# A change to a kernel

A Trainium2 kernel in Tile for eight cores. Each change is traced through the code before it is run; then its result is given, and at the end why.

## The inputs

From the reference program:

~~~python
D_MODEL = 1024
BATCH = 1
SEQ = 128
DEPTH = 2
DEC_BATCH = 1
DEC_SEQ = 1024
PAST_LEN = 256
GRID_W = 64
N_MIXERS = 2
N_GLA_LAYERS = (DEPTH + N_MIXERS - 1) // N_MIXERS
N_FNET_LAYERS = DEPTH // N_MIXERS
GLA_HEADS = 4
GLA_QK = D_MODEL // 2
GLA_V = D_MODEL
GLA_DK = GLA_QK // GLA_HEADS
GLA_DV = GLA_V // GLA_HEADS
GATE_RANK = 16
GATE_TAU = 16.0
CHUNK = 64
GLA_IN = 2 * GLA_QK + 2 * GLA_V + 2 * GATE_RANK
FNET_GROUPS = 4
FNET_GW = D_MODEL // FNET_GROUPS
FFN_DIM = 2816
CONV_W = 3
EPS = 1e-6
kernel_name = "hybrid_gla_fnet_diffusion_step"
_drawn_inputs = setup_float32
def setup_float32(seed: int = 0) -> dict:
    key = jax.random.key(0)
    ks = jax.random.split(key, 24)
    f32 = jnp.float32
    nrm = lambda k, shape, s: jax.random.normal(k, shape, f32) * s
    D = D_MODEL
    return {
        'x_prompt': nrm(ks[0], (BATCH, SEQ, D), 1.0),
        'x_sample': nrm(ks[1], (DEC_BATCH, DEC_SEQ, D), 1.0),
        'state_gla': nrm(ks[2], (DEC_BATCH, N_GLA_LAYERS, 2, GLA_HEADS, GLA_DK, GLA_DV), 0.5),
        'c': nrm(ks[3], (DEC_BATCH, D), 1.0),
        'c_ctx': nrm(ks[4], (D,), 1.0),
        'norm_mix_g': 1.0 + nrm(ks[5], (DEPTH, D), 0.02),
        'norm_ffn_g': 1.0 + nrm(ks[6], (DEPTH, D), 0.02),
        'w_mod': nrm(ks[7], (DEPTH, D, 6 * D), 0.5 * D ** -0.5),
        'b_mod': nrm(ks[8], (DEPTH, 6 * D), 0.02),
        'gla_w_in': nrm(ks[9], (N_GLA_LAYERS, D, GLA_IN), D ** -0.5),
        'gla_w_g2': nrm(ks[10], (N_GLA_LAYERS, 2, GATE_RANK, GLA_QK), GATE_RANK ** -0.5),
        'gla_b_g': nrm(ks[11], (N_GLA_LAYERS, 2, GLA_QK), 0.1),
        'gla_norm_g': 1.0 + nrm(ks[12], (N_GLA_LAYERS, GLA_DV), 0.02),
        'gla_w_o': nrm(ks[13], (N_GLA_LAYERS, GLA_V, D), GLA_V ** -0.5),
        'fnet_w_in': nrm(ks[14], (N_FNET_LAYERS, D, D), D ** -0.5),
        'fnet_w_o': nrm(ks[15], (N_FNET_LAYERS, D, D), D ** -0.5),
        'ffn_w_up': nrm(ks[16], (DEPTH, D, 2 * FFN_DIM), D ** -0.5),
        'ffn_conv_w': nrm(ks[17], (DEPTH, CONV_W, FFN_DIM), CONV_W ** -0.5),
        'ffn_conv_b': nrm(ks[18], (DEPTH, FFN_DIM), 0.02),
        'ffn_w_down': nrm(ks[19], (DEPTH, FFN_DIM, D), FFN_DIM ** -0.5),
        'final_norm_g': 1.0 + nrm(ks[20], (D,), 0.02),
    }
def setup_float32(seed=0):
    import zlib
    import numpy as np
    out = dict(_drawn_inputs(seed))
    spreads = {}
    factors = {'state_gla': 8.0,
     'norm_ffn_g': 7.225,
     'gla_norm_g': 8.0,
     'ffn_conv_b': 8.0,
     'final_norm_g': 2.946}
    for name, (base, spread) in spreads.items():
        noise = np.random.default_rng([zlib.crc32(name.encode()), seed]).standard_normal(out[name].shape)
        drawn = base * np.exp(spread * noise) if base else spread * noise
        out[name] = __import__('jax').numpy.asarray(drawn.astype(out[name].dtype))
    for name, factor in factors.items():
        out[name] = (out[name] * factor).astype(out[name].dtype)
    return out
def setup_inputs():
    return {k: jnp.asarray(v).astype(jnp.bfloat16) for k, v in setup_float32(0).items()}
~~~

## The kernel

This version passes the check below. Parts that the changes do not touch are left out, as marked.

~~~python
import numpy as np
import ml_dtypes
from concourse import bass, mybir
BF = mybir.dt.bfloat16
F32 = mybir.dt.float32
OP = mybir.AluOpType
AF = mybir.ActivationFunctionType
AX = mybir.AxisListType
ALL = [list(range(8))]
C8 = ("core_a", "core_b", "hbm")
T = 144
FB = [(0, 128), (128, 128), (256, 96)]
def input_shard_spec():
    return {
        "x_prompt": (None, C8, None),
        "x_sample": (None, C8, None),
        "state_gla": (None, None, None, ("core_a", "core_b"), None, "hbm"),
        "c": (None, C8),
        "c_ctx": (C8,),
        "w_mod": (None, C8, None),
        "ffn_conv_w": (None, None, C8),
        "ffn_conv_b": (None, C8),
        "ffn_w_down": (None, C8, None),
    }
# ... lines 25 to 31 left out
    sb = ((p[:, None] >= np.arange(16)[None, :]) & (p[:, None] < 16)).astype(np.float64)
# ... lines 33 to 50 left out
def kernel(tc, ins, outs):
    nc = tc.nc
    V, S, P, G = nc.vector, nc.scalar, nc.tensor, nc.gpsimd
    ET = mybir.EngineType
# ... lines 55 to 58 left out
    SYNC = mybir.DependencyInfo(mybir.DependencyClass.Sync, mybir.DependencyReason.DATA)
    with tc.sbuf_pool(name="sb", bufs=1) as sp, tc.psum_pool(name="ps", bufs=8) as pp, \
            tc.manual_schedule(engines={ET.PE, ET.Activation, ET.DVE, ET.SP}):
        def sb(shape, dt=BF, name=None, tag=None, bufs=1):
            return sp.tile(shape, dt, name=name, tag=tag or name, bufs=bufs)
        def ps(dt=F32):
            return pp.tile([128, 512 if dt == F32 else 1024], dt, name="ps", tag="ps")
        def ld(out, in_, eng=None, after=None):
            i = (eng or nc.sync).dma_start(out=out, in_=in_)
            if after is not None:
                tc.add_manual_dep(i.ins, after.ins.name, SYNC)
            return i
        chain = []
        st = {}
        def ldc(out, in_, n=3):
            i = ld(out, in_, after=chain[-n] if len(chain) >= n else None)
            chain.append(i)
            return i
        def coll(dst, src, pat, kind):
            with tc.collective(replica_groups=ALL, shared_outs=[dst], sems=1) as cc:
                (recv,) = cc.sems
                inc = cc.remote_dma_broadcast_einops(dst, src, remote_sem=recv, **{kind: pat})
                cc.wait_inc(recv, inc, acquire=[dst])
        def a2a(dst, src):
            coll(dst, src, "R p S f -> S p R f", "rearrange")
        def ag(dst, src):
            coll(dst, src, "R p f -> S p R f", "repeat")
        def TT(o, a, b, op):
            return V.tensor_tensor(o, a, b, op)
        NLE = "natural_log_exp_and_others"
        SIL = "silu_and_others"
# ... lines 90 to 96 left out
        wm0 = sb([128, 6144], BF, "wm0")
        wqk = sb([128, 8, 1056], BF, "wqk")
# ... lines 99 to 140 left out
        MOD = sb([128, 96, 2], F32, "MOD")
        BM = sb([128, 128], F32, "BM")
        BM2 = sb([128, 64], F32, "BM2")
        mp = sb([128, 96, 2], F32, "mp")
        mall = sb([128, 8, 112], F32, "mall")
        def mods_part(b0, b1, w, cs):
            p = ps()
            for b in range(b0, b1):
                P.matmul(p[:, (b - b0) * 2:(b - b0) * 2 + 2], w[:, (b % 48) * 128 - cs:(b % 48) * 128 + 128 - cs], sc[:], start=True, stop=True)
            return V.tensor_copy(mp[:, b0:b1, :].rearrange("p a b -> p (a b)"), p[:, 0:(b1 - b0) * 2])
        def mods_ag(b0, b1):
            n = (b1 - b0) * 2
            ag(mall[:, :, 0:n], mp[:, b0:b1, :].rearrange("p a b -> p (a b)"))
        def mods_sum(b0, b1):
            n = (b1 - b0) * 2
            mv = MOD[:, b0:b1, :].rearrange("p a b -> p (a b)")
            V.tensor_reduce(mv, mall[:, :, 0:n].rearrange("p r f -> p f r"), AX.X, OP.add)
            TT(MOD[:, b0:b1, :], MOD[:, b0:b1, :], BM[:, b0:b1].unsqueeze(2).to_broadcast([128, b1 - b0, 2]), OP.add)
# ... lines 159 to 183 left out
        S.activation(sqf[:, 0:1024], xl[:], AF.Square, accum_out=ssq[:, 0:1])
        V.scalar_tensor_tensor(xg0[:], xc[:], 1.0, xc[:], OP.mult, OP.mult, accum_out=ssq[0:16, 1:2])
        S.activation(rs0[:], ssq[:], AF.Ln, bias=epst[:], scale=1.0 / 1024)
        S.activation(rs0[:], rs0[:], AF.Exp, scale=-0.5)
        xnl = sb([128, 1024], BF, "xnl", tag="act", bufs=3)
        xnc = sb([16, 1024], BF, "xnc", tag="RS")
        V.tensor_scalar(xnl[:], xl[:], rs0[:, 0:1], None, OP.mult)
        V.tensor_scalar(xnc[:], xc[:], rs0[0:16, 1:2], None, OP.mult)
        pn0, pn1, pnc = ps(BF), ps(BF), ps(BF)
        for k in range(8):
# ... lines 194 to 201 left out
        def rstd_of(sqv, w, out, n=1024.0):
            p = ps()
            for k in range(8):
                P.matmul(p[:, 0:w], ones, sqv[:, k, :], start=(k == 0), stop=(k == 7))
            S.activation(out, p[:, 0:w], AF.Ln, bias=epst[:], scale=1.0 / n)
            S.activation(out, out, AF.Exp, scale=-0.5)
        def gain(l, j, goff):
            g = sb([128, 8, 2], F32, f"G{l}{j}")
            b0 = l * 48 + (j + 1) * 8
            V.scalar_tensor_tensor(g[:], MOD[:, b0:b0 + 8, :], 1.0, BM[:, goff:goff + 8].unsqueeze(2).to_broadcast([128, 8, 2]), OP.add, OP.mult)
            b1 = l * 48 + j * 8
            return g, MOD[:, b1:b1 + 8, :]
        mods_sum(0, 16)
        g, bb = gain(0, 0, 96)
        hT = sb([128, 8, T], BF, "h")
        for k in range(4):
            V.tensor_scalar(hT[:, k, 0:128], pn0[:, k * 128:(k + 1) * 128], g[:, k, 0:1], bb[:, k, 0:1], OP.mult, OP.add)
            S.activation(hT[:, 4 + k, 0:128], pn1[:, k * 128:(k + 1) * 128], AF.Identity, bias=bb[:, 4 + k, 0:1], scale=g[:, 4 + k, 0:1])
        hct = sb([128, 8, 16], F32, "hct", tag="Dc1")
        TT(hct[:], pnc[:, 0:128].rearrange("p (k t) -> p k t", k=8), g[:, :, 1:2].to_broadcast([128, 8, 16]), OP.mult)
        TT(hT[:, :, 128:144], hct[:], bb[:, :, 1:2].to_broadcast([128, 8, 16]), OP.add)
        def proj(w, c0, rhs, nb, evict, group=2, wd=T):
            for b in range(0, nb, group):
                p = ps()
                for i in range(group):
                    for k in range(8):
                        P.matmul(p[:, i * wd:(i + 1) * wd], w[:, k, c0 + (b + i) * 128:c0 + (b + i + 1) * 128], rhs(k), start=(k == 0), stop=(k == 7))
                evict(b, p)
        p = ps()
        for k in range(8):
            P.matmul(p[0:32, 0:T], wqk[:, k, 1024:1056], hT[:, k, :], start=(k == 0), stop=(k == 7))
        glr = sb([33, T], BF, "glr", tag="vrows")
        V.memset(glr[32:33, :], 1.0)
# ... lines 235 to 237 left out
        PP = sb([128, 2, 4 * T + 1], F32, "PP", tag="u")
        V.memset(PP[:, 0, 0:1], 0.0)
        V.memset(PP[:, 1, 0:1], 0.0)
        for z in range(2):
            for i0 in (0, 2):
                p = ps()
                for i in range(2):
                    s = z * 4 + i0 + i
                    P.matmul(p[:, i * T:(i + 1) * T], w2[:, s * 128:(s + 1) * 128], glr[:], start=True, stop=True)
                c0, c1 = (z * 4 + i0) * T, (z * 4 + i0 + 2) * T
                S.activation(gl_[:, c0:c1], p[:, 0:2 * T], AF.Abs)
                V.tensor_scalar(gm[:, c0:c1], p[:, 0:2 * T], 0.0, None, OP.min)
            zc = slice(z * 4 * T, (z + 1) * 4 * T)
            S.activation(gl_[:, zc], gl_[:, zc], AF.Exp, scale=-1.0)
            S.activation(gl_[:, zc], gl_[:, zc], AF.Ln, bias=1.0)
        qk = sb([128, 8, T], BF, "qk", tag="act", bufs=3)
        vT = G1[:, 0:1152].rearrange("p (a t) -> p a t", a=8)
        KS = G1[:, 1152:2176].rearrange("p (a t) -> p a t", a=8)
        kst = G1[:, 2176:3200].rearrange("p (a t) -> p a t", a=8)
        El = G1[:, 4224:5248].rearrange("p (a t) -> p a t", a=8)
        KSC = G1[:, 5248:5376].rearrange("p (a t) -> p a t", a=8)
        hk = lambda k: hT[:, k, :]
        f2 = lambda ap: ap.rearrange("p a t -> p (a t)")
        proj(wqk, 512, hk, 4, lambda b, p: S.copy(f2(qk[:, 4 + b:6 + b, :]), p[:, 0:2 * T]))
        DD1 = sb([128, 2, 8, 128], F32, "DD1", tag="HA")
        DD2 = sb([128, 2, 8, 128], F32, "DD2", tag="HB")
        D1, D2, Dd, Dl = DD1[:, 0], DD1[:, 1], DD2[:, 0], DD2[:, 1]
        Dc1 = sb([128, 8, 16], F32, "Dc1")
        Dc2 = sb([128, 8, 16], F32, "Dc2")
        dec = sb([128, 8, 2], F32, "dec")
        EAB = sb([128, 4, 8, 128], BF, "EAB", tag="yrB")
        E1, E2, Ep, Em = EAB[:, 0], EAB[:, 1], EAB[:, 2], EAB[:, 3]
        Ec1 = sb([128, 8, 16], BF, "Ec1")
        Ec2 = sb([128, 8, 16], BF, "Ec2")
        Ecd = sb([128, 8, 16], BF, "Ecd")
        QS = sb([128, 8, 128], BF, "QS", tag="act", bufs=3)
        W3 = sb([128, 3072], BF, "W3", tag="wd")
        QD, KD, XL = (W3[:, i * 1024:(i + 1) * 1024].rearrange("p (a t) -> p a t", a=8) for i in range(3))
        QC = sb([128, 8, 16], BF, "QC")
        KDC = sb([128, 8, 16], BF, "KDC")
        r16 = 1.0 / 16
        PSz = [PP[:, z, 0:576].rearrange("p (s t) -> p s t", t=T) for z in range(2)]
        PIz = [PP[:, z, 1:577].rearrange("p (s t) -> p s t", t=T) for z in range(2)]
        bc = lambda ap, n: ap.to_broadcast([128, 4, n])
        zsl = [slice(0, 4), slice(4, 8)]
        ql, kl = qk[:, 0:4, 0:128], qk[:, 4:8, 0:128]
        qc, kc = qk[:, 0:4, 128:144], qk[:, 4:8, 128:144]
        M_ = lambda o, a, b: TT(o, a, b, OP.mult)
        vt = sb([128, 1024], BF, "vt", tag="act", bufs=3)
        def vproj(b):
            p = ps()
            for i in range(2):
                for k in range(8):
                    P.matmul(p[:, i * T:(i + 1) * T], wv[:, k, (b + i) * 128:(b + i + 1) * 128], hT[:, k, :], start=(k == 0), stop=(k == 7))
            S.copy(f2(vT[:, b:2 + b, :]), p[:, 0:2 * T])
        def GD(z):
            zs, X, PS_, PI_ = zsl[z], (PIz if z == 0 else PSz)[z], PSz[z], PIz[z]
            GT = lambda o, a, b: G.tensor_tensor(o, a, b, OP.subtract)
            for i in range(2):
                GT(Dd[:, zs, 64 * i:64 * i + 64], X[:, :, 64 * i:64 * i + 64], bc(PI_[:, :, 64 * i + 31:64 * i + 32], 64))
            GT(Dl[:, zs, :], X[:, :, 0:128], bc(PI_[:, :, 63:64], 128))
            if z == 1:
                GT(D2[:, zs, :], X[:, :, 0:128], bc(PI_[:, :, 127:128], 128))
                GT(Dc2[:, zs, :], X[:, :, 128:144], bc(PI_[:, :, 143:144], 16))
            else:
                GT(D1[:, zs, :], X[:, :, 0:128], bc(PS_[:, :, 0:1], 128))
                GT(Dc1[:, zs, :], X[:, :, 128:144], bc(PS_[:, :, 128:129], 16))
        for z in range(2):
            zs, X, PS_, PI_ = zsl[z], (PIz if z == 0 else PSz)[z], PSz[z], PIz[z]
            zc = slice(z * 4 * T, (z + 1) * 4 * T)
            V.tensor_tensor_scan(PP[:, z, 1:577], gm[:, zc], gl_[:, zc], 0.0, OP.add, OP.subtract)
            if z == 0:
                TT(D2[:, zs, :], X[:, :, 0:128], bc(PI_[:, :, 127:128], 128), OP.subtract)
                TT(Dc2[:, zs, :], X[:, :, 128:144], bc(PI_[:, :, 143:144], 16), OP.subtract)
                vproj(0)
                S.activation(E2[:, zs, :], D2[:, zs, :], AF.Exp, scale=-r16)
                S.activation(Ec2[:, zs, :], Dc2[:, zs, :], AF.Exp, scale=-r16)
                GD(0)
                vproj(2)
                vproj(4)
            else:
                TT(D1[:, zs, :], X[:, :, 0:128], bc(PS_[:, :, 0:1], 128), OP.subtract)
                TT(Dc1[:, zs, :], X[:, :, 128:144], bc(PS_[:, :, 128:129], 16), OP.subtract)
                S.activation(E1[:, zs, :], D1[:, zs, :], AF.Exp, scale=r16)
                S.activation(Ec1[:, zs, :], Dc1[:, zs, :], AF.Exp, scale=r16)
                GD(1)
                vproj(6)
            TT(dec[:, zs, 0:1], PI_[:, :, 127:128], PS_[:, :, 0:1], OP.subtract)
            TT(dec[:, zs, 1:2], PI_[:, :, 143:144], PS_[:, :, 128:129], OP.subtract)
        S.activation(dec[:], dec[:], AF.Exp, scale=r16)
        M_(KS[:, 0:4, :], kl, E2[:, 0:4, :])
        M_(KSC[:, 0:4, :], kc, Ec2[:, 0:4, :])
        M_(KS[:, 4:8, :], kl, E1[:, 4:8, :])
        M_(KSC[:, 4:8, :], kc, Ec1[:, 4:8, :])
        pk = ps(BF)
        for s in range(8):
# ... lines 334 to 336 left out
        for b in range(8):
            P.transpose(pv[:, b * 128:(b + 1) * 128], vT[:, b, 0:128], ident)
        S.copy(vt[:], pv[:])
        pkc = ps(BF)
        for s in range(8):
            P.transpose(pkc[0:16, s * 128:(s + 1) * 128], KSC[:, s, :], ident)
        S.copy(f2(ksct[0:16]), pkc[0:16, :])
        pvc = ps(BF)
        for b in range(8):
# ... lines 346 to 348 left out
        UsL32, UsC32, UrL32, UrC32 = Us2[:, 0], Us2[:, 1], Ur2[:, 0], Ur2[:, 1]
        UsC, UrC, UsL, UrL = (t.bitcast(BF) for t in (UsC32, UrC32, UsL32, UrL32))
        decv = dec[:].rearrange("p (z h) c -> p h z c", z=2)
        for a in range(2):
            V.tensor_copy(UsL32[:, a:8:2, 128:130], decv[:, :, :, 0])
        for h in range(4):
            p = ps()
            for z in range(2):
                P.matmul(p[:, z * 256:(z + 1) * 256], kst[:, 4 * z + h, :], vt[:, h * 256:(h + 1) * 256], start=True, stop=True)
            o = UsL[:, 2 * h:2 * h + 2, 0:256].rearrange("p a (z d) -> p z a d", z=2)
            i = p[:].rearrange("p (z a d) -> p z a d", z=2, a=2)
            ev = (S.copy if h % 2 == 0 else V.tensor_copy)(o, i)
        a2a(UrL32, UsL32)
        for i, o in enumerate((0, 256, 512, 768)):
            chain.append(ld(wo[:, :, o:o + 256], wov[:, :, o:o + 256], after=ev if i < 2 else chain[-2]))
        S.copy(vct[0:16, :], pvc[0:16, :])
        for a in range(2):
            V.tensor_copy(UsC32[:, a:8:2, 128:130], decv[:, :, :, 1])
        for h in range(4):
            p = ps()
            for z in range(2):
                P.matmul(p[:, z * 256:(z + 1) * 256], ksct[:, 4 * z + h, :], vct[:, h * 256:(h + 1) * 256], start=True, stop=True)
            o = UsC[:, 2 * h:2 * h + 2, 0:256].rearrange("p a (z d) -> p z a d", z=2)
            i = p[:].rearrange("p (z a d) -> p z a d", z=2, a=2)
            (S.copy if h % 2 == 0 else V.tensor_copy)(o, i)
        a2a(UrC32, UsC32)
        proj(wqk, 0, hk, 4, lambda b, p: S.mul(f2(qk[:, b:2 + b, :]), p[:, 0:2 * T], 128.0 ** -0.5))
        rsb = []
        RS = sb([128, 8, T], BF, "RS")
        proj(wr, 0, hk, 8, lambda b, p: rsb.append(p))
        V.tensor_scalar(Dd, Dd, 640.0, -640.0, OP.min, OP.max)
        V.tensor_scalar(Dc1[:, 0:4, :], Dc1[:, 0:4, :], -1280.0, None, OP.max)
        V.tensor_scalar(Dc2[:, 4:8, :], Dc2[:, 4:8, :], 1280.0, None, OP.min)
        S.activation(E1[:, 0:4, :], D1[:, 0:4, :], AF.Exp, scale=r16)
        S.activation(E2[:, 4:8, :], D2[:, 4:8, :], AF.Exp, scale=-r16)
        S.activation(Ec1[:, 0:4, :], Dc1[:, 0:4, :], AF.Exp, scale=r16)
        S.activation(Ec2[:, 4:8, :], Dc2[:, 4:8, :], AF.Exp, scale=-r16)
        ShL = [sb([128, 9, 128], F32, f"ShL{i}", tag=("xg", "u")[i]) for i in range(2)]
        ShC = sb([128, 2, 9, 128], F32, "ShC", tag="ysA")
        Sh = [ShL[0], ShL[1], ShC[:, 0], ShC[:, 1]]
        SsLC = sb([128, 2, 8, 256], BF, "SsLC", tag="HA")
        SsL, SsC = SsLC[:, 0], SsLC[:, 1]
        Sall = sb([128, 2, 8, 256], BF, "Sall", tag="yrA")
        fin = sb([128, 256], BF, "fin")
        dcv = (UrL32[:, :, 128:130], UrC32[:, :, 128:130])
        V.tensor_copy(Sh[0][:, 0, :], s0[:, 0, :])
        V.tensor_copy(Sh[1][:, 8, :], s0[:, 1, :])
        S.copy(SsL[:, 0, 0:128], s0[:, 0, :])
        S.copy(SsL[:, 7, 128:256], s0[:, 1, :])
        def chain_step(ch, c):
            src, dst, u = (c, c + 1, c) if ch % 2 == 0 else (8 - c, 7 - c, 7 - c)
            V.scalar_tensor_tensor(Sh[ch][:, dst, :], Sh[ch][:, src, :], dcv[ch // 2][:, u, ch % 2:ch % 2 + 1], (UrL, UrC)[ch // 2][:, u, (ch % 2) * 128:(ch % 2) * 128 + 128], OP.mult, OP.add)
        c0 = 0
        for n in (3, 2, 2):
            for c in range(c0, c0 + n):
                for ch in range(2):
                    chain_step(ch, c)
            S.copy(SsL[:, c0 + 1:c0 + n + 1, 0:128], Sh[0][:, c0 + 1:c0 + n + 1, :])
            S.copy(SsL[:, 7 - c0 - n:7 - c0, 128:256], Sh[1][:, 8 - c0 - n:8 - c0, :])
            if c0 < 5:
                hs = slice(0, 64) if c0 == 0 else slice(64, 128)
                S.activation(El[:, :, hs], Dl[:, :, hs], AF.Exp, scale=-r16 if c0 == 0 else r16)
            c0 += n
        a2a(Sall[:, 0], SsL)
        S.activation(Ep, Dd, AF.Exp, scale=r16)
        S.activation(Em, Dd, AF.Exp, scale=-r16)
        S.activation(Ecd[:, 0:4, :], Dc1[:, 0:4, :], AF.Exp, scale=-r16)
        S.activation(Ecd[:, 4:8, :], Dc2[:, 4:8, :], AF.Exp, scale=r16)
        S.preload_act_table_set(SIL)
        for i in range(4):
            S.activation(f2(RS[:, 2 * i:2 * i + 2, :]), rsb[i][:, 0:2 * T], AF.Silu)
        S.preload_act_table_set(NLE)
        z0, z1 = zsl
        M_(QD[:, z0, :], ql, Ep[:, z0, :])
        M_(QD[:, z1, :], ql, Em[:, z1, :])
        M_(KD[:, z0, :], kl, Em[:, z0, :])
        M_(KD[:, z1, :], kl, Ep[:, z1, :])
        M_(XL[:, z0, 0:64], kl[:, :, 0:64], El[:, z0, 0:64])
        M_(XL[:, z0, 64:128], ql[:, :, 64:128], El[:, z0, 64:128])
        M_(XL[:, z1, 0:64], ql[:, :, 0:64], El[:, z1, 0:64])
        M_(XL[:, z1, 64:128], kl[:, :, 64:128], El[:, z1, 64:128])
        M_(QS[:, z0, :], ql, E1[:, z0, :])
        M_(QS[:, z1, :], ql, E2[:, z1, :])
        M_(QC[:, z0, :], qc, Ec1[:, z0, :])
        M_(QC[:, z1, :], qc, Ec2[:, z1, :])
        M_(KDC[:, z0, :], kc, Ecd[:, z0, :])
        M_(KDC[:, z1, :], kc, Ecd[:, z1, :])
        A = sb([128, 8, 128], BF, "A")
        Ac = sb([128, 8, 16], BF, "Ac")
        V.memset(Ac[:], 0.0)
        for z in range(2):
            p = ps()
            p1 = ps()
            for h in range(4):
                s = 4 * z + h
                P.matmul(p[:, h * 128:(h + 1) * 128], KD[:, s, :], QD[:, s, :], start=True, stop=True)
            for h in range(4):
                s = 4 * z + h
                P.matmul(p1[:, h * 64:(h + 1) * 64], XL[:, s, :], XL[:, s, 64:128] if z == 0 else XL[:, s, 0:64], start=True, stop=True)
            TT(A[:, 4 * z:4 * z + 4, :], p[:].rearrange("p (h t) -> p h t", h=4), mask[z].unsqueeze(1).to_broadcast([128, 4, 128]), OP.mult)
            pv = p1[:, 0:256].rearrange("p (h t) -> p h t", h=4)
            if z == 0:
                V.tensor_copy(A[0:64, 0:4, 64:128], pv[0:64])
            else:
                V.tensor_copy(A[64:128, 4:8, 0:64], pv[64:128])
        p = ps()
        for s in range(8):
            P.matmul(p[0:16, s * 16:(s + 1) * 16], KDC[:, s, :], QC[:, s, :], start=True, stop=True)
        for z in range(2):
            TT(Ac[0:16, 4 * z:4 * z + 4, :], p[0:16, 64 * z:64 * z + 64].rearrange("p (h t) -> p h t", h=4), mask16[z][0:16].unsqueeze(1).to_broadcast([16, 4, 16]), OP.mult)
        pt = ps(BF)
        P.transpose(pt[:, 0:10], vrows2[:], ident[0:10, 0:10])
        for b, (o, n) in enumerate(FB):
            P.transpose(pt[0:n, 10 + 8 * b:18 + 8 * b], cwr[:, o:o + n], ident[0:8, 0:8])
        V.tensor_copy(BM2[:, 0:26], pt[:, 0:26])
        V.tensor_copy(BM2[0:96, 26:34], pt[0:96, 26:34])
        for b in range(2):
            V.tensor_scalar(RS[:, b:8:2, :], RS[:, b:8:2, :], BM2[:, 8 + b:9 + b], None, OP.mult)
        mods_part(16, 40, wm0, 0)
        mods_ag(16, 40)
        V.memset(Sh[2][:, 0, :], 0.0)
        V.memset(Sh[3][:, 8, :], 0.0)
        for c in range(3):
            for ch in range(2, 4):
                chain_step(ch, c)
        def ctx_rest():
            for c in range(3, 8):
                for ch in range(2, 4):
                    chain_step(ch, c)
            S.copy(SsC[:, :, 0:128], Sh[2][:, 0:8, :])
            S.copy(SsC[:, :, 128:256], Sh[3][:, 1:9, :])
            a2a(Sall[:, 1], SsC)
            V.tensor_copy(fin[:, 0:128], Sh[2][:, 8, :])
            V.tensor_copy(fin[:, 128:256], Sh[3][:, 0, :])
            mods_sum(16, 40)
        SaL, SaC = Sall[:, 0], Sall[:, 1]
        og = sb([128, 8, T], BF, "og")
        osq = W3[:, 0:1152].rearrange("p (a t) -> p a t", a=8)
        xg2 = sb([128, 8, T], F32, "xg2", tag="xg")
        HALF = ((0, 64), (64, 80))
        def o_mm(hf):
            c0, w = HALF[hf]
            banks = []
            for b0 in ((0,) if hf == 0 else (0, 4)):
                nb = 8 if hf == 0 else 4
                p = ps()
                for bi in range(nb):
                    blk = b0 + bi
                    h = blk // 2
                    lo = bi * w
                    for z in range(2):
                        P.matmul(p[:, lo:lo + 64], vt[:, blk * 128:(blk + 1) * 128], A[:, 4 * z + h, c0:c0 + 64], start=(z == 0), stop=False)
                    for z in range(2):
                        P.matmul(p[:, lo:lo + 64], SaL[:, blk, z * 128:(z + 1) * 128], QS[:, 4 * z + h, c0:c0 + 64], start=False, stop=(z == 1))
                    if hf == 1:
                        for z in range(2):
                            P.matmul(p[:, lo + 64:lo + 80], vct[:, blk * 128:(blk + 1) * 128], Ac[:, 4 * z + h, :], start=(z == 0), stop=False)
                        for z in range(2):
                            P.matmul(p[:, lo + 64:lo + 80], SaC[:, blk, z * 128:(z + 1) * 128], QC[:, 4 * z + h, :], start=False, stop=(z == 1))
                pv = p[:, 0:nb * w].rearrange("p (b t) -> p b t", b=nb)
                banks.append((b0, nb, pv))
            return banks
        def o_post(hf, banks):
            c0, w = HALF[hf]
            for b0, nb, pv in banks:
                S.activation(osq[:, b0:b0 + nb, c0:c0 + w], pv, AF.Square)
            p = ps()
            orstd = sb([128, 4, 80], F32, "orstd")
            for h in range(4):
                for a in range(2):
                    P.matmul(p[:, h * w:(h + 1) * w], ones, osq[:, 2 * h + a, c0:c0 + w], start=(a == 0), stop=(a == 1))
            rv = orstd[:, :, 0:w]
            S.activation(rv, p[:, 0:4 * w].rearrange("p (h t) -> p h t", h=4), AF.Ln, bias=epst[:], scale=1.0 / 256)
            S.activation(rv, rv, AF.Exp, scale=-0.5)
            ot = sb([128, 8, 80], F32, "ot", tag="tmp")
            for b0, nb, pv in banks:
                for a in range(2):
                    TT(ot[:, b0 + a:b0 + nb:2, 0:w], pv[:, a:nb:2, :], orstd[:, b0 // 2:(b0 + nb) // 2, 0:w], OP.mult)
            TT(og[:, :, c0:c0 + w], ot[:, :, 0:w], RS[:, :, c0:c0 + w], OP.mult)
        def gadd(hf, d0, nd, pv, l, j):
            c0, w = HALF[hf]
            tmp = sb([128, 8, 80], F32, "tmp")
            gt = MOD[:, l * 48 + j * 8 + d0:l * 48 + j * 8 + d0 + nd, :]
            TT(tmp[:, 0:nd, 0:64], pv[:, :, 0:64], gt[:, :, 0:1].to_broadcast([128, nd, 64]), OP.mult)
            if hf == 1:
                TT(tmp[:, 0:nd, 64:80], pv[:, :, 64:80], gt[:, :, 1:2].to_broadcast([128, nd, 16]), OP.mult)
            xv = xT[:, d0:d0 + nd, c0:c0 + w]
            st["ev"] = TT(xv, tmp[:, 0:nd, 0:w], xv, OP.add)
            S.activation(sq[:, d0:d0 + nd, c0:c0 + w], xv, AF.Square)
        def proj_half(hf, w_, src, evict):
            c0, w = HALF[hf]
            for d0 in ((0,) if hf == 0 else (0, 4)):
                nd = 8 if hf == 0 else 4
                p = ps()
                for i in range(nd):
                    for k in range(8):
                        P.matmul(p[:, i * w:(i + 1) * w], w_[:, k, (d0 + i) * 128:(d0 + i + 1) * 128], src[:, k, c0:c0 + w] if src.shape[2] == T else src[:, k, :], start=(k == 0), stop=(k == 7))
                evict(d0, nd, p[:, 0:nd * w].rearrange("p (d t) -> p d t", d=nd))
        def scaled(hf, out, g, op=OP.mult):
            pass
        def norm_half(hf, gb, dst):
            c0, w = HALF[hf]
            g, bb = gb
            xgv = xg2[:, :, c0:c0 + w]
            TT(xgv[:, :, 0:64], xT[:, :, c0:c0 + 64], g[:, :, 0:1].to_broadcast([128, 8, 64]), OP.mult)
            if hf == 1:
                TT(xgv[:, :, 64:80], xT[:, :, 128:144], g[:, :, 1:2].to_broadcast([128, 8, 16]), OP.mult)
            rs = sb([128, T], F32, "rstd", bufs=2)
            rstd_of(sq[:, :, c0:c0 + w], w, rs[:, 0:w])
            TT(xgv, xgv, rs[:, 0:w].unsqueeze(1).to_broadcast([128, 8, w]), OP.mult)
            TT(dst[:, :, 0:64], xgv[:, :, 0:64], bb[:, :, 0:1].to_broadcast([128, 8, 64]), OP.add)
            if hf == 1:
                TT(dst[:, :, 64:80], xgv[:, :, 64:80], bb[:, :, 1:2].to_broadcast([128, 8, 16]), OP.add)
        hbuf = {}
        def hhalf(hf):
            return sb([128, 8, HALF[hf][1]], BF, f"h{'AB'[hf]}", tag=("vct", "hB")[hf])
        def ffn_in(hf, l, gb):
            hh = hhalf(hf)
            norm_half(hf, gb, hh)
            w = HALF[hf][1]
            H = sb([128, 8, 8 * w], BF, f"H{'AB'[hf]}", tag=f"H{'AB'[hf]}")
            ag(H[:], f2(hh[:]))
            return H[:].rearrange("p r (k t) -> p r k t", k=8)
        S.copy(xT[:, :, 0:128], px[:].rearrange("p (k t) -> p k t", k=8))
        o_post(0, o_mm(0))
        ctx_rest()
        proj_half(0, wo, og, lambda d0, nd, pv: gadd(0, d0, nd, pv, 0, 2))
        S.copy(xT[:, :, 128:144], pxc[:, 0:128].rearrange("p (k t) -> p k t", k=8))
        oB = o_mm(1)
        gb = {}
        def load_up(l, after=None):
            wu = sb([128, 8, 2, 352], BF, f"wu{l}", tag="wu")
            src = ins["ffn_w_up"][l].rearrange("(k p) n -> p k n", p=128)
            ld(wu[:, :, 0, :], src[:, :, bass.ds(pid * 352, 352)], after=after)
            ld(wu[:, :, 1, :], src[:, :, bass.ds(pid * 352 + 2816, 352)])
            return wu
        def load_down(l):
            wd = sb([128, 3, 1024], BF, f"wd{l}", tag="wd")
            ld(wd[:, 0:2, :], ins["ffn_w_down"][l, 0:256].rearrange("(b p) n -> p b n", p=128))
            ld(wd[0:96, 2, :], ins["ffn_w_down"][l, 256:352, :])
            return wd
        wu0 = load_up(0)
        gb0 = gain(0, 3, 112)
        HA0 = ffn_in(0, 0, gb0)
        o_post(1, oB)
        proj_half(1, wo, og, lambda d0, nd, pv: gadd(1, d0, nd, pv, 0, 2))
        HB0 = ffn_in(1, 0, gb0)
        S.preload_act_table_set(SIL)
        ld(wm0[:, 5120:6144], ins["w_mod"][0, :, 5120:6144])
        wd0 = load_down(0)
        gate = []
        epst2 = ssq[:, 0:1]
        def up_half(hf, l, wu, H, u):
            for b, (o, n) in enumerate(FB):
                cwv = lambda t: BM2[0:n, 10 + b * 8 + l * 3 + t:11 + b * 8 + l * 3 + t]
                cbv = BM2[0:n, 16 + b * 8 + l:17 + b * 8 + l]
                pr = []
                for w in range(2):
                    bk = [ps()] if hf == 0 else [ps(), ps()]
                    for k in range(8):
                        lw = wu[:, k, w, o:o + n]
                        if hf == 0:
                            P.matmul(bk[0][0:n, :], lw, H[:, :, k, :], start=(k == 0), stop=(k == 7))
                        else:
                            for i in range(2):
                                P.matmul(bk[i][0:n, 0:320], lw, H[:, 4 * i:4 * i + 4, k, :], start=(k == 0), stop=(k == 7))
                    pr.append(bk)
                if hf == 0 and b == 1:
                    gate.append(S.copy(epst2, epst[:]))
                act = sb([128, 8, 64], F32, "act", tag="act", bufs=3)
                sa = sb([128, 8, 80], BF, "sa", bufs=2)
                wt = HALF[hf][1]
                for i, pa in enumerate(pr[0]):
                    nr = 8 if hf == 0 else 4
                    src = pa[0:n, 0:nr * wt].rearrange("p (r t) -> p r t", t=wt)[:, :, 0:64]
                    dst = act[0:n, i * 4:i * 4 + nr, :]
                    S.activation(dst, src, AF.Identity, bias=cbv, scale=cwv(1))
                    V.scalar_tensor_tensor(dst[:, :, 1:64], src[:, :, 0:63], cwv(0), dst[:, :, 1:64], OP.mult, OP.add)
                    V.scalar_tensor_tensor(dst[:, :, 0:63], src[:, :, 1:64], cwv(2), dst[:, :, 0:63], OP.mult, OP.add)
                if hf == 1:
                    cb = sb([128, 130], F32, "cb")
                    actc = sb([128, 128], F32, "actc", tag="Dc1")
                    V.memset(cb[:, 0:130:129], 0.0)
                    for i, pa in enumerate(pr[0]):
                        S.copy(cb[0:n, 1 + 64 * i:65 + 64 * i].rearrange("p (r t) -> p r t", t=16), pa[0:n, 0:320].rearrange("p (r t) -> p r t", t=80)[:, :, 64:80])
                    S.activation(actc[0:n], cb[0:n, 1:129], AF.Identity, bias=cbv, scale=cwv(1))
                    V.scalar_tensor_tensor(actc[0:n], cb[0:n, 0:128], cwv(0), actc[0:n], OP.mult, OP.add)
                    V.scalar_tensor_tensor(actc[0:n], cb[0:n, 2:130], cwv(2), actc[0:n], OP.mult, OP.add)
                S.activation(sa[0:n, :, 0:64], act[0:n], AF.Silu)
                if hf == 1:
                    S.activation(sa[0:n, :, 64:80], actc[0:n].rearrange("p (r t) -> p r t", t=16), AF.Silu)
                for i, pg in enumerate(pr[1]):
                    nr = 8 if hf == 0 else 4
                    TT(u[0:n, b, i * 4:i * 4 + nr, :], sa[0:n, i * 4:i * 4 + nr, 0:wt], pg[0:n, 0:nr * wt].rearrange("p (r t) -> p r t", t=wt), OP.mult)
        def down_d(hf, wd, u, d, ys, dd, ei):
            wt = HALF[hf][1]
            for i in ((0,) if hf == 0 else (0, 1)):
                nr = 8 if hf == 0 else 4
                p = ps()
                for b, (o, n) in enumerate(FB):
                    P.matmul(p[:, 0:nr * wt], wd[0:n, b, d * 128:(d + 1) * 128], u[0:n, b, 4 * i:4 * i + nr, :].rearrange("p r t -> p (r t)"), start=(b == 0), stop=(b == 2))
                e = (S.copy if (ei + i) % 2 else V.tensor_copy)
                e(ys[:, 4 * i:4 * i + nr, dd * wt:(dd + 1) * wt], p[:, 0:nr * wt].rearrange("p (r t) -> p r t", t=wt))
        def sum_piece(hf, yr, d0, l):
            wt = HALF[hf][1]
            p = ps()
            for r in range(8):
                P.matmul(p[:, 0:4 * wt], ident, yr[:, r, :], start=(r == 0), stop=(r == 7))
            gadd(hf, d0, 4, p[:, 0:4 * wt].rearrange("p (d t) -> p d t", d=4), l, 5)
        def ffn(l, wu, wd, HA, HB, mid_up, mid_down, pre_sum, next_half):
            U = sb([128, 3456], BF, "u", tag="u")
            uA = U[:, 0:1536].rearrange("p (b r t) -> p b r t", b=3, r=8)
            uB = U[:, 1536:3456].rearrange("p (b r t) -> p b r t", b=3, r=8)
            up_half(0, l, wu, HA, uA)
            mid_up()
            up_half(1, l, wu, HB, uB)
            mid_down()
            Y = []
            for hf in range(2):
                nm = "AB"[hf]
                w4 = 4 * HALF[hf][1]
                YS = sb([128, 2, 8, w4], BF, f"YS{nm}", tag=f"ys{nm}")
                YR = sb([128, 2, 8, w4], BF, f"YR{nm}", tag=f"yr{nm}")
# ... lines 672 to 691 left out
            next_half(1)
        fw = sb([128, 8, 1024], BF, "fw", tag="wqk")
        fo = sb([128, 8, 1024], BF, "fo", tag="wo")
        tab = sb([128, 4, 2, 2, 512], BF, "tab", tag="wv")
        wm1 = sb([128, 6144], BF, "wm1", tag="wr")
        fall = sb([128, 8, 256], BF, "fall", tag="ysA")
        def mid_up0():
            ld(wm1[:], ins["w_mod"][1], after=gate[0])
            ld(fw[:], ins["fnet_w_in"][0].rearrange("(k p) n -> p k n", p=128))
            ld(tab[:].rearrange("p a b c d -> p (a b c d)"), big_d[:, :])
            ld(cst[:, 544:1824], small_d[:, 544:1824])
            ag(fall[:], fin[:])
            for z in range(2):
                for h in range(4):
                    ld(outs[2][0, 0, z, h].rearrange("k (a d) -> k a d", a=2), fall[:, 2 * h:2 * h + 2, z * 128:(z + 1) * 128])
        def mid_down0():
            mods_part(40, 48, wm0, 0)
            mods_part(48, 96, wm1, 0)
            mods_ag(40, 96)
        def pre_sum0():
            mods_sum(40, 96)
            st["gb"] = gain(1, 0, 104)
            st["gb2"] = gain(1, 3, 120)
        ur = sb([128, 8, T], BF, "ur", tag="og")
        def fnet_in(hf):
            hh = hhalf(hf)
            norm_half(hf, st["gb"], hh)
            c0, w = HALF[hf]
            u_ = sb([128, 8, w], BF, f"us{hf}", tag=("h", "orstd")[hf])
            evs = []
            proj_half(hf, fw, hh, lambda d0, nd, pv: evs.append(S.copy(u_[:, d0:d0 + nd, :], pv)))
            if hf == 1:
                fov = ins["fnet_w_o"][0].rearrange("(k p) n -> p k n", p=128)
                for i in range(2):
                    ld(fo[:, :, 512 * i:512 * i + 512], fov[:, :, 512 * i:512 * i + 512], after=evs[-1])
            a2a(ur[:, :, c0:c0 + w], u_[:])
        ffn(0, wu0, wd0, HA0, HB0, mid_up0, mid_down0, pre_sum0, fnet_in)
        uc = sb([128, 128], BF, "uc", tag="QC")
        V.tensor_copy(uc[:].rearrange("p (r t) -> p r t", t=16), ur[:, :, 128:144])
        pt = ps(BF)
# ... lines 732 to 735 left out
        uab = sb([128, 2, 512], BF, "uab", tag="A")
        uct = sb([128, 128], BF, "uct", tag="KDC")
        uhi = sb([128, 512], BF, "uhi", tag="tmp")
        S.copy(uhi[:], pt[:, 512:1024])
        TT(uab[:, 0, :], pt[:, 0:512], uhi[:], OP.add)
        TT(uab[:, 1, :], pt[:, 0:512], uhi[:], OP.subtract)
        S.copy(uct[:], pt2[:, 0:128])
        VS0 = sb([128, 8, 2, 64], BF, "VS0", tag="ysA")
        VS1 = sb([128, 8, 2, 80], BF, "VS1", tag="ysB")
# ... lines 745 to 751 left out
        for par, VS, VR in ((0, VS0, VR0), (1, VS1, VR1)):
            for cs_ in range(2):
                p = ps()
                for t in range(4):
                    P.matmul(p[:], uab[:, par, t * 128:(t + 1) * 128], tab[:, t, par, cs_, :], start=(t == 0), stop=(t == 3))
                ev = (V.tensor_copy if cs_ else S.copy)(VS[:, :, cs_, 0:64], p[:].rearrange("p (r t) -> p r t", t=64))
            a2a(f3(VR[:]), f3(VS[:]))
        wu1 = load_up(1, ev)
        wd1 = load_down(1)
        fT = sb([128, 8, T], BF, "fT", tag="RS")
        for par, VR in ((0, VR0), (1, VR1)):
            w = 64 if par == 0 else 80
            for g0 in ((0,) if par == 0 else (0, 2)):
# ... lines 765 to 773 left out
                pv = p[:, 0:2 * ng * w].rearrange("p (b t) -> p b t", t=w)
                (S.copy if par == 0 or g0 else V.tensor_copy)(fT[:, 2 * g0:2 * g0 + 2 * ng, par:128:2], pv[:, :, 0:64])
                if par:
                    S.copy(fT[:, 2 * g0:2 * g0 + 2 * ng, 128:144], pv[:, :, 64:80])
        proj_half(0, fo, fT, lambda d0, nd, pv: gadd(0, d0, nd, pv, 1, 2))
        HA1 = ffn_in(0, 1, st["gb2"])
        proj_half(1, fo, fT, lambda d0, nd, pv: gadd(1, d0, nd, pv, 1, 2))
        HB1 = ffn_in(1, 1, st["gb2"])
        S.preload_act_table_set(SIL)
        def final(hf):
            c0, w = HALF[hf]
            yT = sb([128, 8, w], BF, f"yT{hf}", tag=("vct", "hB")[hf])
            xgv = xg2[:, :, c0:c0 + w]
            TT(xgv, xT[:, :, c0:c0 + w], BM2[:, 0:8].unsqueeze(2).to_broadcast([128, 8, w]), OP.mult)
            rs = sb([128, T], F32, "rstd", bufs=2)
            rstd_of(sq[:, :, c0:c0 + w], w, rs[:, 0:w])
# ... lines 790 to 804 left out
~~~

## The check

Each version is built for the chip and then run in the instruction-level simulator with its race detector on. The run must end, and the outputs must be finite and agree with the reference within bounds. A version can fail by a data race, a semaphore race, a deadlock, NaN or inf, wrong values, a read of memory that it has not written, or a refusal by the build. The simulator fills memory that was never written with NaN and refuses most reads of bytes that still belong to an earlier tile. Tile gives a tile its slot at its first write; tiles of one tag take their slots in the order in which the code first writes them, while other ready work may be reordered; a deadlock over slots is found when the kernel is built.

## Change 1, to the kernel above

~~~diff
--- before.py
+++ after.py
@@ -376,13 +376,12 @@
         rsb = []
         RS = sb([128, 8, T], BF, "RS")
         proj(wr, 0, hk, 8, lambda b, p: rsb.append(p))
+        mods_part(16, 40, wm0, 0)
         V.tensor_scalar(Dd, Dd, 640.0, -640.0, OP.min, OP.max)
         V.tensor_scalar(Dc1[:, 0:4, :], Dc1[:, 0:4, :], -1280.0, None, OP.max)
         V.tensor_scalar(Dc2[:, 4:8, :], Dc2[:, 4:8, :], 1280.0, None, OP.min)
-        S.activation(E1[:, 0:4, :], D1[:, 0:4, :], AF.Exp, scale=r16)
-        S.activation(E2[:, 4:8, :], D2[:, 4:8, :], AF.Exp, scale=-r16)
-        S.activation(Ec1[:, 0:4, :], Dc1[:, 0:4, :], AF.Exp, scale=r16)
-        S.activation(Ec2[:, 4:8, :], Dc2[:, 4:8, :], AF.Exp, scale=-r16)
+        S.activation(Ep, Dd, AF.Exp, scale=r16)
+        S.activation(Em, Dd, AF.Exp, scale=-r16)
         ShL = [sb([128, 9, 128], F32, f"ShL{i}", tag=("xg", "u")[i]) for i in range(2)]
         ShC = sb([128, 2, 9, 128], F32, "ShC", tag="ysA")
         Sh = [ShL[0], ShL[1], ShC[:, 0], ShC[:, 1]]
@@ -395,9 +394,9 @@
         V.tensor_copy(Sh[1][:, 8, :], s0[:, 1, :])
         S.copy(SsL[:, 0, 0:128], s0[:, 0, :])
         S.copy(SsL[:, 7, 128:256], s0[:, 1, :])
-        def chain_step(ch, c):
+        def chain_step(ch, c, eng=V):
             src, dst, u = (c, c + 1, c) if ch % 2 == 0 else (8 - c, 7 - c, 7 - c)
-            V.scalar_tensor_tensor(Sh[ch][:, dst, :], Sh[ch][:, src, :], dcv[ch // 2][:, u, ch % 2:ch % 2 + 1], (UrL, UrC)[ch // 2][:, u, (ch % 2) * 128:(ch % 2) * 128 + 128], OP.mult, OP.add)
+            eng.scalar_tensor_tensor(Sh[ch][:, dst, :], Sh[ch][:, src, :], dcv[ch // 2][:, u, ch % 2:ch % 2 + 1], (UrL, UrC)[ch // 2][:, u, (ch % 2) * 128:(ch % 2) * 128 + 128], OP.mult, OP.add)
         c0 = 0
         for n in (3, 2, 2):
             for c in range(c0, c0 + n):
@@ -410,8 +409,11 @@
                 S.activation(El[:, :, hs], Dl[:, :, hs], AF.Exp, scale=-r16 if c0 == 0 else r16)
             c0 += n
         a2a(Sall[:, 0], SsL)
-        S.activation(Ep, Dd, AF.Exp, scale=r16)
-        S.activation(Em, Dd, AF.Exp, scale=-r16)
+        mods_ag(16, 40)
+        S.activation(E1[:, 0:4, :], D1[:, 0:4, :], AF.Exp, scale=r16)
+        S.activation(E2[:, 4:8, :], D2[:, 4:8, :], AF.Exp, scale=-r16)
+        S.activation(Ec1[:, 0:4, :], Dc1[:, 0:4, :], AF.Exp, scale=r16)
+        S.activation(Ec2[:, 4:8, :], Dc2[:, 4:8, :], AF.Exp, scale=-r16)
         S.activation(Ecd[:, 0:4, :], Dc1[:, 0:4, :], AF.Exp, scale=-r16)
         S.activation(Ecd[:, 4:8, :], Dc2[:, 4:8, :], AF.Exp, scale=r16)
         S.preload_act_table_set(SIL)
@@ -427,12 +429,14 @@
         M_(XL[:, z0, 64:128], ql[:, :, 64:128], El[:, z0, 64:128])
         M_(XL[:, z1, 0:64], ql[:, :, 0:64], El[:, z1, 0:64])
         M_(XL[:, z1, 64:128], kl[:, :, 64:128], El[:, z1, 64:128])
-        M_(QS[:, z0, :], ql, E1[:, z0, :])
-        M_(QS[:, z1, :], ql, E2[:, z1, :])
-        M_(QC[:, z0, :], qc, Ec1[:, z0, :])
-        M_(QC[:, z1, :], qc, Ec2[:, z1, :])
-        M_(KDC[:, z0, :], kc, Ecd[:, z0, :])
-        M_(KDC[:, z1, :], kc, Ecd[:, z1, :])
+        V.memset(Sh[2][:, 0, :], 0.0)
+        V.memset(Sh[3][:, 8, :], 0.0)
+        def ctx_chain(c0, c1):
+            for c in range(c0, c1):
+                for ch in range(2, 4):
+                    chain_step(ch, c)
+            S.copy(SsC[:, c0:c1, 0:128], Sh[2][:, c0:c1, :])
+            S.copy(SsC[:, 8 - c1:8 - c0, 128:256], Sh[3][:, 9 - c1:9 - c0, :])
         A = sb([128, 8, 128], BF, "A")
         Ac = sb([128, 8, 16], BF, "Ac")
         V.memset(Ac[:], 0.0)
@@ -451,6 +455,12 @@
                 V.tensor_copy(A[0:64, 0:4, 64:128], pv[0:64])
             else:
                 V.tensor_copy(A[64:128, 4:8, 0:64], pv[64:128])
+        M_(QS[:, z0, :], ql, E1[:, z0, :])
+        M_(QS[:, z1, :], ql, E2[:, z1, :])
+        M_(QC[:, z0, :], qc, Ec1[:, z0, :])
+        M_(QC[:, z1, :], qc, Ec2[:, z1, :])
+        M_(KDC[:, z0, :], kc, Ecd[:, z0, :])
+        M_(KDC[:, z1, :], kc, Ecd[:, z1, :])
         p = ps()
         for s in range(8):
             P.matmul(p[0:16, s * 16:(s + 1) * 16], KDC[:, s, :], QC[:, s, :], start=True, stop=True)
@@ -464,23 +474,12 @@
         V.tensor_copy(BM2[0:96, 26:34], pt[0:96, 26:34])
         for b in range(2):
             V.tensor_scalar(RS[:, b:8:2, :], RS[:, b:8:2, :], BM2[:, 8 + b:9 + b], None, OP.mult)
-        mods_part(16, 40, wm0, 0)
-        mods_ag(16, 40)
-        V.memset(Sh[2][:, 0, :], 0.0)
-        V.memset(Sh[3][:, 8, :], 0.0)
-        for c in range(3):
-            for ch in range(2, 4):
-                chain_step(ch, c)
+        ctx_chain(0, 4)
         def ctx_rest():
-            for c in range(3, 8):
-                for ch in range(2, 4):
-                    chain_step(ch, c)
-            S.copy(SsC[:, :, 0:128], Sh[2][:, 0:8, :])
-            S.copy(SsC[:, :, 128:256], Sh[3][:, 1:9, :])
+            ctx_chain(4, 8)
             a2a(Sall[:, 1], SsC)
-            V.tensor_copy(fin[:, 0:128], Sh[2][:, 8, :])
-            V.tensor_copy(fin[:, 128:256], Sh[3][:, 0, :])
-            mods_sum(16, 40)
+            S.copy(fin[:, 0:128], Sh[2][:, 8, :])
+            S.copy(fin[:, 128:256], Sh[3][:, 0, :])
         SaL, SaC = Sall[:, 0], Sall[:, 1]
         og = sb([128, 8, T], BF, "og")
         osq = W3[:, 0:1152].rearrange("p (a t) -> p a t", a=8)
@@ -537,8 +536,8 @@
             S.activation(sq[:, d0:d0 + nd, c0:c0 + w], xv, AF.Square)
         def proj_half(hf, w_, src, evict):
             c0, w = HALF[hf]
-            for d0 in ((0,) if hf == 0 else (0, 4)):
-                nd = 8 if hf == 0 else 4
+            for d0 in (0, 4):
+                nd = 4
                 p = ps()
                 for i in range(nd):
                     for k in range(8):
@@ -571,10 +570,10 @@
             return H[:].rearrange("p r (k t) -> p r k t", k=8)
         S.copy(xT[:, :, 0:128], px[:].rearrange("p (k t) -> p k t", k=8))
         o_post(0, o_mm(0))
+        mods_sum(16, 40)
         ctx_rest()
         proj_half(0, wo, og, lambda d0, nd, pv: gadd(0, d0, nd, pv, 0, 2))
         S.copy(xT[:, :, 128:144], pxc[:, 0:128].rearrange("p (k t) -> p k t", k=8))
-        oB = o_mm(1)
         gb = {}
         def load_up(l, after=None):
             wu = sb([128, 8, 2, 352], BF, f"wu{l}", tag="wu")
@@ -590,6 +589,7 @@
         wu0 = load_up(0)
         gb0 = gain(0, 3, 112)
         HA0 = ffn_in(0, 0, gb0)
+        oB = o_mm(1)
         o_post(1, oB)
         proj_half(1, wo, og, lambda d0, nd, pv: gadd(1, d0, nd, pv, 0, 2))
         HB0 = ffn_in(1, 0, gb0)
~~~

### Trace

1. The hunks, in order.
 - H1: `mods_part(16, 40, wm0, 0)` moves up behind `proj(wr, ...)` (one "ps" bank, `mp`). The exps into `Ep`/`Em` (read `Dd`) take the place of the exps into `E1`, `E2`, `Ec1`, `Ec2` (read `D1`, `D2`, `Dc1`, `Dc2`).
 - H2: `chain_step` gains `eng=V`.
 - H3: after `a2a(Sall[:, 0], SsL)` come `mods_ag(16, 40)` (`mp`, `mall`) and the four displaced exps.
 - H4: the `QS`/`QC`/`KDC` products leave; the memsets of `Sh[2]`, `Sh[3]` and `ctx_chain` arrive (`SsC`, `ShC`).
 - H5: the products return after the `A` loop.
 - H6: `ctx_chain(0, 4)`; `ctx_rest` is shortened; `fin` is copied by the Scalar engine.
 - H7: `proj_half` always uses two pieces of `nd = 4`.
 - H8: `mods_sum(16, 40)` moves in front of `ctx_rest()`.
 - H9/H10: `o_mm(1)` moves behind `ffn_in(0, 0, gb0)`; tag "vct" is concerned.

2. H1, `mods_part`. It writes `p[:, 0:48]` with 24 blocks, reads `wm0` columns 2048 to 5119 and writes `mp[:, 16:40, :]`. The four banks in `rsb` are still held, since their Silu readers come later. Does the fifth bank jam? `px` and `pxc` are also alive, and their allocation is left out. At most 4 + 2 + 1 = 7 of 8 banks are live, and the new one is freed by a Vector copy that needs only these matmuls. The load into columns 5120:6144 stays later. No jam arises on the printed lines.

3. H1, `Ep` and `Em`. They read `Dd` after `V.tensor_scalar(Dd, Dd, 640.0, ...)`, so the clamped values are used. `EAB` is one tile under "yrB", already written by `E2`/`E1`, so no new slot is taken. `Dd` and `Dl` are halves of `DD2`, tag "HB". Order and values hold.

4. H3, the displaced exps. `E1` reads `D1 = DD1[:, 0]` and `E2` reads `D2 = DD1[:, 1]`, where `DD1 = sb([128, 2, 8, 128], F32, "DD1", tag="HA")` with `bufs=1`. What else lives under "HA"? `SsLC = sb([128, 2, 8, 256], BF, "SsLC", tag="HA")`. The sizes are 2·8·128·4 = 8192 bytes and 2·8·256·2 = 8192 bytes, in one slot. `SsLC` must therefore wait for every accessor of `DD1`.

5. The first write to `SsLC`. The first one in code order is `S.copy(SsL[:, 0, 0:128], s0[:, 0, :])`, followed by `S.copy(SsL[:, 7, 128:256], s0[:, 1, :])`. Both are on the Scalar engine, ahead of the chain loops. Before the change, the last readers of `DD1` were `S.activation(E1[:, 0:4, :], D1[:, 0:4, :], ...)` and the `E2` exp, both in front of those copies, so the slot was free in order.

6. The Scalar queue after the change, in code order:
 - `Ep`, `Em`
 - `S.copy(SsL[:, 0, ...])`, `S.copy(SsL[:, 7, ...])`
 - c0 = 0: copies of `SsL` rows 1..3 and 5..7 halves 4..6, `El` first half
 - c0 = 3: `SsL` copies, `El` second half
 - c0 = 5: `SsL` copies for n = 2
 - then `E1`, `E2`, `Ec1`, `Ec2`

 The first `SsL` copy waits for the release of `DD1`. That release waits for `E1` on `D1[:, 0:4, :]` and `E2` on `D2[:, 4:8, :]`. Both stand behind the copy on the same engine.

7. Can the scheduler lift the two exps in front of the copy? Their data are ready early, as `D1` and `D2` come from the scan and `GD`. However, the context says `tc.manual_schedule(engines={ET.PE, ET.Activation, ET.DVE, ET.SP})`, which names the Activation engine. Its order is then that of the code, and the Trainium skill describes the ScalarE queue as strict FIFO. Nothing on another engine can retire the exps in its place. The cycle copy → release of `DD1` → `E1`/`E2` → copy is closed.

8. Could the two tiles avoid sharing? `sb` passes `tag=tag or name, bufs=bufs`; both name "HA" and neither passes `bufs`. No hunk alters either line, so the count stays at one.

9. H2, H4 and H6, the context chain. `eng` is always `V`. For `ctx_chain(0, 4)`: channel 2 writes rows 1..4 and rows 0..3 are copied; channel 3 writes rows 7, 6, 5, 4 and `Sh[3][:, 5:9]` goes to `SsC[:, 4:8]`. For (4, 8): rows 4..7 of channel 2, and `Sh[3][:, 1:5]` to `SsC[:, 0:4]`. This equals the former whole copies. The memsets precede the first step, and `fin` reads row 8 and row 0 after the last step. Indices agree.

10. H3, H8: `mods_ag(16, 40)` follows `mods_part`'s copy into `mp`. `mall[:, :, 0:48]` is next read by `mods_sum(16, 40)`, before the first `gadd` that needs `MOD` blocks 16..23. Nothing overwrites `mall` between them on the printed lines.

11. H5: `KDC`, `QC` and `QS` are written before the score matmuls and `o_mm` that read them. Order holds.

12. H7: `d0` = 0 and 4 with `nd = 4`, w = 64 gives 256 columns per bank. `gadd(0, d0, 4, ...)` uses `tmp[:, 0:4, 0:64]` and blocks 16..19, then 20..23. `fnet_in` writes `u_[:, d0:d0 + 4, :]`. Shapes agree.

13. H9/H10: `hhalf(0)` has tag "vct", and `o_mm(1)` reads `vct` after the code first writes the new tile. Is this a second cycle? The new tile's writer is a Vector `TT` in `norm_half`. `o_mm(1)` is on the Tensor engine, behind only the `rstd_of` matmuls, which need `sq` and not the new tile. Its other operands (`vt`, `A`, `SaL`, `QS`, `Ac`, `SaC`, `QC`) do not come from `hh`. The Tensor engine can reach those reads and free the slot, so no cycle follows here. The engine differs between waiter and releaser, unlike step 6.

14. Weighing. Indices, values, banks and the other moves hold on the printed lines. The "HA" slot is needed by the first `SsL` copy while the last readers of its previous tile stand behind that copy in the fixed order of the same engine. It is met on every schedule in which the Scalar engine keeps code order, and it precedes any execution, since slot deadlocks are found at the build. The forecast is a deadlock, with the reach of `manual_schedule` as the remaining doubt.

Verdict before the run: it deadlocks (chance of passing: 8 in 100).

### Result

The version deadlocked.

~~~text
concourse.bass_interp.DeadlockException: Deadlock detected!
Tile wu0_956 (needed by I-957, InstDMACopy from kernel.py::67) is waiting for a slot of tag 'wu' of pool 'sb' (bufs=1); all of that tag's slots are held by G1_128.
Tile SsLC_688 (needed by I-693, InstTensorCopy from kernel.py::395) is waiting for a slot of tag 'HA' of pool 'sb' (bufs=1); all of that tag's slots are held by DD1_344.
If the tiles on a line above must be live at the same time, raise bufs= for their tag or give some of them another tag.
Core 0, ins I-694, InstTensorCopy from kernel.py::396 deadlocked waiting for instruction I-693, InstTensorCopy from kernel.py::395 to start in instruction I-694
Core 0, ins I-701, InstTensorCopy from kernel.py::405 deadlocked waiting for instruction I-694, InstTensorCopy from kernel.py::396 to start in instruction I-701
Core 0, ins I-702, InstTensorCopy from kernel.py::406 deadlocked waiting for instruction I-701, InstTensorCopy from kernel.py::405 to start in instruction I-702
Core 0, ins I-703, InstActivation from kernel.py::409 deadlocked waiting for instruction I-702, InstTensorCopy from kernel.py::406 to start in instruction I-703
Core 0, ins I-708, InstTensorCopy from kernel.py::405 deadlocked waiting for instruction I-703, InstActivation from kernel.py::409 to start in instruction I-708
Core 0, ins I-709, InstTensorCopy from kernel.py::406 deadlocked waiting for instruction I-708, InstTensorCopy from kernel.py::405 to start in instruction I-709
Core 0, ins I-710, InstActivation from kernel.py::409 deadlocked waiting for instruction I-709, InstTensorCopy from kernel.py::406 to start in instruction I-710
Core 0, ins I-715, InstTensorCopy from kernel.py::405 deadlocked waiting for instruction I-710, InstActivation from kernel.py::409 to start in instruction I-715
Core 0, ins I-719, InstRemoteDMABroadcastHostgenTriggerAnt from kernel.py::80 deadlocked waiting for 
~~~

## Trying a fix

Step 6 found this: SsLC_688, needed by I-693, waits for tag 'HA' held by DD1_344. I-694 onwards queue behind it. A repair can separate the two tiles; tag "wqk" is roomy, last read by proj(wqk, 0, ...), and spares the displaced exps.

~~~diff
--- before.py
+++ after.py
@@ -386,5 +386,5 @@
         ShC = sb([128, 2, 9, 128], F32, "ShC", tag="ysA")
         Sh = [ShL[0], ShL[1], ShC[:, 0], ShC[:, 1]]
-        SsLC = sb([128, 2, 8, 256], BF, "SsLC", tag="HA")
+        SsLC = sb([128, 2, 8, 256], BF, "SsLC", tag="wqk")
         SsL, SsC = SsLC[:, 0], SsLC[:, 1]
         Sall = sb([128, 2, 8, 256], BF, "Sall", tag="yrA")
~~~

The first SsL copy now waits only for matmuls on wqk, issued earlier. The slot has 16896 bytes against 8192, so no space is added. The load of fw must wait for both sends from SsLC, which precede it in code. The wu0 line looks like a consequence. Left-out users of "wqk" and a hidden fault around vct remain as risks. Chance of passing: 82 in 100.

The patched version passed the check.

The run confirms that separating `SsLC` from `DD1` clears both slot waits; it does not test each hunk alone, and the patched version was not run on a chip. The patch cures the fault and keeps every move. It gives up freedom for `fw`, whose load now also waits for both sends from `SsLC`. By the same reasoning, moving the `E1` and `E2` exps back in front of the first `SsL` copy would also break this cycle; that was not run. "waits only for matmuls on wqk" is too narrow: the copy also reads `s0`.

## Why change 1 failed

Two tiles of one tag with `bufs=1` take turns: the later one gets its slot at its first write, once every access to the earlier one is over. The rule is Tile's slot rule, and the code and the message bear it out. Before the change the `E1` and `E2` exps stood in front of the first `SsL` copy in the Scalar engine's fixed order, and that protected the shared tag.

On a chip. The build stops while the instructions are being ordered, so no program exists and nothing reaches a chip.

The trace in hindsight. Steps 4 to 8 decided it, and they hold apart from one detail of step 6. There the copies for c0 = 0 fill `SsL` rows 1..3 (first half) and rows 4..6 (second half, from `Sh[1]` rows 5..7). The diff also has nine hunks, so there is no H10: the old `oB = o_mm(1)` line leaves in H8 and the new one arrives in H9. The doubt over whether `manual_schedule` fixes the Scalar order is settled by the message, where each Scalar instruction waits for the one before it in code. Step 2 rested on left-out bank allocations for `px` and `pxc`, and step 13's "vct" argument on reasoning; the patched version keeps both moves and passes. The trace did not foresee the `wu0` line. It was a consequence: views of `G1` have readers and writers behind the stuck copy, such as the `El` exps, and the wait went away with no edit to `wu0` or `G1`.

To carry over. When instructions move later on an engine whose order is fixed by `manual_schedule`, check for each tile they read or write whether a later tile that must take over its slot (with `bufs=1`, the next tile of the same tag) is first written ahead of them on that same engine, or ahead of something that they need on another engine.
